# A change to a kernel

A Trainium2 kernel in raw Bass. Each change is traced through the code before it is run; then its result is given, and at the end why.

## The inputs

From the reference program:

~~~python
D_MODEL = 1024
BATCH = 1
SEQ = 512
DEPTH = 1
CHUNK = 64
Q_BLOCK = 128
SB_HEADS = 8
SB_HD = 64
SB_DIM = SB_HEADS * SB_HD
ML_HEADS = 4
ML_HD = 128
ML_DIM = ML_HEADS * ML_HD
CONV_W = 4
MEM_LEN = 256
MEM_HEADS = 4
MEM_HD = 128
MEM_DIM = MEM_HEADS * MEM_HD
N_BRANCH = 3
N_KEYS = 128
N_EXPERTS = N_KEYS * N_KEYS
PEER_HEADS = 8
PEER_QDIM = 256
PEER_HALF = PEER_QDIM // 2
PEER_TOPK = 16
PEER_BLOCK = 128
EPS = 1e-6
IN_COLS = 3 * SB_DIM + 3 * ML_DIM + 2 * ML_HEADS + ML_DIM + MEM_DIM + N_BRANCH * D_MODEL
kernel_name = "hybrid_stickbreak_mlstm_memxattn_peer"
_drawn_inputs = setup_inputs
def setup_inputs(seed: int = 0) -> dict:
    key = jax.random.key(seed)
    ks = jax.random.split(key, 26)
    def nrm(k, shape, scale):
        return jax.random.normal(k, shape, jnp.float32) * scale
    L = DEPTH
    return {
        "x": nrm(ks[0], (BATCH, SEQ, D_MODEL), 1.0),
        "mem": nrm(ks[1], (BATCH, MEM_LEN, D_MODEL), 1.0),
        "g_mix": 1.0 + nrm(ks[2], (L, D_MODEL), 0.1),
        "w_in": nrm(ks[3], (L, D_MODEL, IN_COLS), D_MODEL ** -0.5),
        "b_igate": nrm(ks[4], (L, ML_HEADS), 0.1),
        "b_fgate": 3.0 + nrm(ks[5], (L, ML_HEADS), 0.5),
        "conv_w": nrm(ks[6], (L, CONV_W, 2 * ML_DIM), 0.5),
        "conv_b": nrm(ks[7], (L, 2 * ML_DIM), 0.02),
        "ml_norm_g": 1.0 + nrm(ks[8], (L, ML_HD), 0.1),
        "mem_norm_g": 1.0 + nrm(ks[9], (L, D_MODEL), 0.1),
        "w_mem_kv": nrm(ks[10], (L, D_MODEL, 2 * MEM_DIM), D_MODEL ** -0.5),
        "q_norm_g": 1.0 + nrm(ks[11], (L, MEM_HD), 0.1),
        "k_norm_g": 1.0 + nrm(ks[12], (L, MEM_HD), 0.1),
        "w_sb_o": nrm(ks[13], (L, SB_DIM, D_MODEL), SB_DIM ** -0.5),
        "w_ml_o": nrm(ks[14], (L, ML_DIM, D_MODEL), ML_DIM ** -0.5),
        "w_mem_o": nrm(ks[15], (L, MEM_DIM, D_MODEL), MEM_DIM ** -0.5),
        "b_gate": nrm(ks[16], (L, N_BRANCH * D_MODEL), 0.1),
        "w_out": nrm(ks[17], (L, D_MODEL, D_MODEL), D_MODEL ** -0.5),
        "g_ffn": 1.0 + nrm(ks[18], (L, D_MODEL), 0.1),
        "w_peer_q": nrm(ks[19], (L, D_MODEL, PEER_HEADS * PEER_QDIM), D_MODEL ** -0.5),
        "peer_k1": nrm(ks[20], (L, PEER_HEADS, N_KEYS, PEER_HALF), PEER_HALF ** -0.5),
        "peer_k2": nrm(ks[21], (L, PEER_HEADS, N_KEYS, PEER_HALF), PEER_HALF ** -0.5),
        "peer_u": nrm(ks[22], (L, N_EXPERTS, D_MODEL), D_MODEL ** -0.5),
        "peer_v": nrm(ks[23], (L, N_EXPERTS, D_MODEL), 0.5),
    }
def setup_inputs(seed=0):
    import zlib
    import numpy as np
    out = dict(_drawn_inputs(seed))
    spreads = {}
    factors = {'b_igate': 64.0, 'conv_b': 3.348, 'q_norm_g': 3.16, 'k_norm_g': 3.259}
    for name, (base, spread) in spreads.items():
        noise = np.random.default_rng([zlib.crc32(name.encode()), seed]).standard_normal(out[name].shape)
        drawn = base * np.exp(spread * noise) if base else spread * noise
        out[name] = __import__('jax').numpy.asarray(drawn.astype(out[name].dtype))
    for name, factor in factors.items():
        out[name] = (out[name] * factor).astype(out[name].dtype)
    return out
~~~

## The kernel

This version passes the check below. Parts that the changes do not touch are left out, as marked.

~~~python
from contextlib import ExitStack
import concourse.bass as bass
import numpy as np
from concourse import mybir
F32 = mybir.dt.float32
F32R = mybir.dt.float32r
BF16 = mybir.dt.bfloat16
U32 = mybir.dt.uint32
ALU = mybir.AluOpType
ACT = mybir.ActivationFunctionType
AX = mybir.AxisListType
P = 128
T = 512
TT = T // P
D = 1024
KD = D // P
# ... lines 17 to 19 left out
MLH = 4
NH = 4
HD = 128
BANK = 512
CAUSAL_AT = [0, 512, 1024, 896]
CAUSAL = 1280
EPS = 1e-6
# ... lines 27 to 29 left out
NKEYS = 128
# ... lines 31 to 33 left out
BLK = 32
NBLK = T // BLK
CH = 4
NCH = NKEYS // CH
RING, N_PRE = 0, NKEYS
N_TOP, PER_BLOCK = 52, 12
# ... lines 40 to 58 stand in the diff
    if isinstance(value, int) and value <= 0:
        return
    eng.wait_ge(sem, value)
def build(nc, A, out, gates_dram, pre_dram, acts_dram):
    ctx = ExitStack()
    with ctx:
        def sb(name, cols, dt=F32, rows=P):
            return ctx.enter_context(nc.sbuf_tensor(name, [rows, cols], dt))
        def sem(name):
            return ctx.enter_context(nc.semaphore(name))
# ... lines 69 to 72 left out
        eps_col = sb("eps_col", 1)
        cols = sb("cols", NCOLS)
        qg_scaled = sb("qg_scaled", 1)
        bif = sb("bif", 2, rows=4)
        sums = sb("sums", 64)
        roots = sb("roots", 64)
        rstd = sb("rstd", 64)
# ... lines 80 to 83 left out
        def carve(name, at, size, dt=F32):
            assert at + size <= STORE, (name, at + size)
            with ExitStack() as held:
                if at:
                    held.enter_context(nc.sbuf_tensor("before_" + name, [P, at], F32))
                place[name] = held.enter_context(nc.sbuf_tensor(name, [P, size], dt))
            return place[name][:, :]
# ... lines 91 to 95 left out
        w_raw = carve("w_raw", 14336, 4096)
# ... lines 97 to 99 left out
        ml_v = carve("ml_v", 32768, TT * MLH * (HD + 1))
        ml_o = carve("ml_o", 34832, 2048)
        mem_q = carve("mem_q", 36880, 2048)
        y_sbT = carve("y_sbT", 38928, 2048)
# ... lines 104 to 109 stand in the diff
        tri_r = carve_r("tri_r", 50704, P)
        ones_r = carve_r("ones_r", 50832, P)
        mask = carve("mask", 50960, P)
# ... lines 113 to 133 left out
        junk = carve("junk", 43008, 1024)
# ... lines 135 to 149 left out
        iota_exp = carve("iota_exp", 17920, 128)
# ... lines 151 to 154 left out
        g_in = carve("g_in", 38912, 4096)
# ... lines 156 to 160 left out
        xr4 = parts(xT_r, KD, T)
        mr4 = parts(memT_r, KD, MEM)
        gr4 = parts(merged_r, KD, T)
        hr4 = parts(hT_r, KD, T)
        h3 = h_res.rearrange("p (t d) -> p t d", d=D)
        hs3 = h_scaled.rearrange("p (t d) -> p t d", d=D)
        xa3 = x_again.rearrange("p (t d) -> p t d", d=D)
        raw3 = w_raw.rearrange("p (s c) -> p s c", c=D)
        wr4 = w_r.rearrange("p (s w c) -> p s w c", s=2, w=2)
# ... lines 170 to 194 left out
        r_abs, r_f, r_lf, r_b, r_a, r_max, r_m, r_zero = (row(n) for n in range(8))
        r_all3 = r_all.rearrange("p (h t) -> p h t", t=T)
        S_X, S_Q, S_K, S_ML, S_H = 0, 6, 22, 30, 46
# ... lines 198 to 218 left out
        v2 = [v.rearrange("p (w c) -> p w c", w=2) for v in v_pairs]
        w2 = w_pairs.rearrange("p (s w t) -> p s w t", s=4, w=2)
        wf = w_f.rearrange("p (s t) -> p s t", t=T)
        g4 = g_in.rearrange("p (s b n t) -> p s b n t", s=2, b=NBLK, n=CH)
        as3 = act_stage.rearrange("p (s t) -> p s t", t=T)
        ai3 = act_in.rearrange("p (s t) -> p s t", t=T)
        stage4 = stage.rearrange("p (s k t) -> p s k t", s=2, t=BLK)
        e_bf = e_rows.bitcast(BF16).rearrange("p (n t) -> p n t", t=T)
        ohb = onehots.bitcast(BF16).rearrange("p (n a k t) -> p n a k t", n=7, a=GT // PAIR, t=PAIR)
        iota3 = iota_exp.bitcast(BF16).rearrange("p (k t) -> p k t", t=PAIR)
        ps = ctx.enter_context(nc.psum_tensor("ps", [P, 8 * BANK], F32))
# ... lines 230 to 236 stand in the diff
        squared, rooted, scaled = sem("squared"), sem("rooted"), sem("scaled")
        turned, xT_hi, xT_out, memT_hi, memT_out = (
            sem("turned"), sem("xT_hi"), sem("xT_out"), sem("memT_hi"), sem("memT_out"))
# ... lines 240 to 245 stand in the diff
        pre_back = [sem(f"pre_back{s}") for s in range(4)]
        y_hi, y_lo, m_hi, m_lo = sem("y_hi"), sem("y_lo"), sem("m_hi"), sem("m_lo")
# ... lines 248 to 263 left out
        h_rooted, h_normed, hT_done, hT_hi, hT_out = (
            sem("h_rooted"), sem("h_normed"), sem("hT_done"), sem("hT_hi"), sem("hT_out"))
# ... lines 266 to 274 left out
        g_read = [sem(f"g_read{s}") for s in range(2)]
# ... lines 276 to 279 left out
        down_done, tile_done, flushed, stored = sem("down_done"), sem("tile_done"), sem("flushed"), sem("stored")
# ... lines 281 to 288 left out
        def _(pool):
# ... lines 290 to 310 left out
            def low_ws(base, count):
                def four(o, m):
                    for q in range(m):
                        n = base + q
                        pool.wait_ge(w_hi_ready, o * 4 + (n + 1))
                        pool.tensor_tensor(wr4[:, n % 2, 1, :], raw3[:, n % 4, :], wr4[:, n % 2, 0, :].bitcast(F32),
                                           ALU.subtract).then_inc(w_lo_ready, 1)
                if count >= 4:
                    with pool.Fori(0, count // 4) as o:
# ... lines 320 to 322 left out
            low_ws(0, I_G + 18)
            for h in range(MLH):
                pool.wait_ge(e_ready, h + 1)
                keep_causal(ew[h], e_masked)
            low_ws(I_G + 18, ITEMS - I_G - 18)
            pool.iota(iota3, pattern=[[1, NKEYS], [0, PAIR]], base=0, channel_multiplier=0,
                      allow_small_or_imprecise_dtypes=True).then_inc(const_made, 1)
            for n in range(N_TOP):
                pool.wait_ge(u_hi, n + 1)
                pool.tensor_tensor(u2[n % 4][:, 1, :], u_raw[n % 4], u2[n % 4][:, 0, :].bitcast(F32),
                                   ALU.subtract).then_inc(u_lo, 1)
        @block.sync
# ... lines 335 to 343 stand in the diff
            sp.dma_start(bif[:, :], A["bif"]).then_inc(params_in, 16)
# ... lines 345 to 356 stand in the diff
                    loaded += 1
                if m == 1:
                    sp.wait_ge(max_out, 16)
                    sp.dma_start(r_all, acts_dram[0, 0:4, :].rearrange("h t -> (h t)").partition_broadcast(P)
                                 ).then_inc(max_in, 16)
# ... lines 362 to 372 left out
            sp.dma_start(xa3, A["x"].rearrange("(t p) d -> p t d", p=P)).then_inc(xa_in, 16)
            for p in range(4, 12):
                load_item(I_BR + p, (I_BR + p) % 4)
                load_pre(p)
# ... lines 377 to 383 stand in the diff
            load_items(I_PQ + 4, ITEMS)
            def load_u(n, s):
                if not isinstance(n, int) or n >= 4:
                    wait_low_u(sp, n - 4)
                sp.dma_start(u_raw[s], A["u"][n]).then_inc(u_in[s], 16)
# ... lines 389 to 398 stand in the diff
            sp.wait_ge(item_done, I_OUT)
            for n in range(2):
                load_u(n, n)
            sp.wait_ge(hT_done, KD)
# ... lines 403 to 420 left out
            with sp.Fori(1, NBLK // 4) as j:
                gate_blocks(j)
            sp.wait_ge(gate_done, T // GT)
            for s in range(2):
                sp.wait_ge(block_stored[s], 16 * NBLK // 2)
            for n in range(N_GATE, NKEYS):
# ... lines 427 to 440 stand in the diff
                    load_act((c + 1) * CH + q, q)
            load_four(0, 0)
            load_g(2, 0)
            for s in range(4):
                sp.wait_ge(act_stored[s], 16 * NKEYS // 4)
            load_four(1, 1)
            load_g(3, 1)
            with sp.Fori(1, NCH // 2 - 1) as j:
                for s in range(2):
# ... lines 450 to 459 stand in the diff
                return pe.transpose(dst, src, ident[0:rows_, 0:rows_])
            def take_item(n):
                pe.wait_ge(w_lo_ready, n + 1)
            def t_item(n, s, b, act, landed=None):
                take_item(n)
                for k in range(KD):
                    if landed is not None:
                        pe.wait_ge(landed, k + 1)
                    for ww, wa in PARTS:
                        ins = pe.matmul(bank(b), wr4[:, s, ww, k * P:(k + 1) * P], act[:, wa, k, :],
                                        start=k == 0 and ww + wa == 0, stop=k == KD - 1 and ww == 1)
                ins.then_inc(item_done, 1)
            def n_item(n, s, j, b0, act, tiles, landed=None):
                take_item(n)
                for k in range(2):
                    if landed is not None:
                        pe.wait_ge(landed, (2 * j + k) // 2 + 1)
# ... lines 477 to 491 left out
            for n in range(4):
                t_item(n, n % 2, n, xr4, landed=xT_out if n == 0 else None)
            pe.wait_ge(scaled, TT + MT)
            for k in range(KD):
# ... lines 496 to 498 left out
                ins.then_inc(turned, 1)
            with pe.Fori(1, I_IF // 4) as i:
# ... lines 501 to 509 stand in the diff
                elif b == 1:
                    pe.wait_ge(proj_out, I_IF)
                    pe.wait_ge(rows_made, 1)
                elif b >= 2:
                    pe.wait_ge(n_out, (b - 1) * TT)
                for j in range(4):
                    n = I_N + 4 * b + j
# ... lines 517 to 547 left out
            def half(h):
                return slice(SBD * h, SBD * h + SBD)
            def sb_scores(p):
# ... lines 551 to 555 left out
                for h in range(2):
                    for kt in range(TT):
                        ins = pe.matmul(causal(h, kt)[:, 0:P], ident_bf, mask_bf, start=False, stop=False,
                                        skip_group_check=True)
                ins.then_inc(z_ready, 1)
            def sb_suffix(h):
                for w, made in enumerate((keep_hi, keep_lo)):
                    pe.wait_ge(made, h + 1)
                    for kt in range(TT):
                        for k2 in range(kt, TT):
                            ins = pe.matmul(causal(h % 2, kt, k2), tri_r if k2 == kt else ones_r,
                                            part(lkr[w][h % 2], k2), start=False, stop=w == 1 and k2 == TT - 1,
                                            skip_group_check=True)
# ... lines 569 to 664 left out
            def branch(b):
                pe.wait_ge(y_lo, b + 1)
                for i in range(4):
                    n, b0 = I_BR + i, 2 * i
                    take_item(b * 4 + n)
                    if isinstance(b, int) and b == 0:
                        pe.wait_ge(*((mlT_out, 2), (mlT_out, MLH), (mpT_out, NH), (my_out, NH))[i])
# ... lines 672 to 684 left out
            for b in range(2):
                pe.wait_ge(br_used, 20 + 4 * b)
                for j in range(4):
                    n = I_OUT + 4 * b + j
                    if n < I_PQ - 1:
                        n_item(n, n % 2, j, 4 * b, gr4, TT, landed=m_lo if b == 0 else None)
            take_item(I_PQ - 1)
            for t in range(TT):
# ... lines 693 to 708 stand in the diff
                ins.then_inc(hT_done, 1)
            def key_scores(g, s):
                pe.wait_ge(pq_out, g + 1)
                at_least(pe, score_out, g - 1)
                for t in range(TT):
                    ins = pe.matmul(bank(4 + s % 2)[:, t * P:(t + 1) * P], qryT3[:, s, t * P:(t + 1) * P],
                                    keysT3[:, g, :] if isinstance(g, int) else keysT[:, bass.ds(g * NKEYS, NKEYS)],
                                    start=True, stop=True)
                ins.then_inc(score_done, 1)
            pe.wait_ge(keys_in, 16)
# ... lines 719 to 731 stand in the diff
                pe.wait_ge(list_ready, t + 1)
                at_least(pe, list_out, t)
                for n in range(3):
                    ins = turn(bank(2)[:, n * P:(n + 1) * P], lists[t % 2].out[:, n, :])
                ins.then_inc(list_turned, 1)
            def up(n, s, first=0, last=16):
                for i in range(first, last):
# ... lines 739 to 753 left out
            def down_tile(n, s, order=(0, 1, 2, 3)):
                pe.wait_ge(v_lo, n + 1)
                pe.wait_ge(w_lo, n + 1)
                for q in order:
                    if isinstance(n, int) and n == 0 and q == 0:
                        pe.wait_ge(gelu_done, NKEYS)
# ... lines 760 to 792 left out
            for n in range(1, CH):
                down_tile(n, n)
            with pe.Fori(1, NCH - 1) as c:
                for s in range(CH):
# ... lines 797 to 805 stand in the diff
            steps = [0]
            def link(ins):
                steps[0] += 1
                ins.then_inc(act_step, 1)
                act.wait_ge(act_step, steps[0])
# ... lines 811 to 816 left out
            for dst, src in ((tri_r, neg_tri[:, :]), (ones_r, neg_ones[:, :]), (ident_bf, ident[:, :]), (mask_bf, mask)):
                act.activation(dst, src, ACT.Copy).then_inc(sb_consts, 1)
            def root_x(i):
                act.activation(roots[:, i:i + 1], sums[:, i:i + 1], ACT.Sqrt, bias=eps_col[:, :],
                               scale=1.0 / D).then_inc(rooted, 1)
# ... lines 822 to 831 left out
            def mem_norm():
# ... lines 833 to 835 left out
                act.activation(roots[:, TT:S_Q], sums[:, TT:S_Q], ACT.Sqrt, bias=eps_col[:, :],
                               scale=1.0 / D).then_inc(rooted, 1)
            def high_w(n, q):
                act.wait_ge(w_in[q], (n // 4 + 1) * 16 if isinstance(n, int) else n * 4 + (16 - 4 * q))
                at_least(act, item_done, n - 1)
                act.activation(wr4[:, q % 2, 0, :], raw3[:, q, :], ACT.Copy).then_inc(w_hi_ready, 1)
# ... lines 842 to 844 left out
            for k in range(KD):
                act.wait_ge(turned, k + 1)
                act.activation(xr4[:, 0, k, :], bank(k), ACT.Copy,
                               scale=cols[:, C_MIX + k:C_MIX + k + 1]).then_inc(xT_hi, 1)
            for n in range(4):
                act.wait_ge(item_done, n + 1)
                act.activation(projT3[:, n, :], bank(n), ACT.Copy, scale=SBD ** -0.5).then_inc(proj_out, 1)
# ... lines 852 to 866 stand in the diff
                for j in range(4):
                    n = I_N + 4 * b + j + 2
                    high_w(n, n % 4)
# ... lines 870 to 934 left out
            def mem_exp(h):
                act.wait_ge(mmax_ready, h + 1)
                at_least(act, mpT_done, h - 1)
                for t in range(TT):
                    at = (h % 2) * 2 * BANK + t * MEM
                    d = 8 + (h % 2) * 4 + t
                    ins = act.activation(probs[h % 2][:, t * MEM:(t + 1) * MEM], ps[:, at:at + MEM], ACT.Exp,
                                         bias=den[:, (h % 2) * 4 + t:(h % 2) * 4 + t + 1], accum_out=den[:, d:d + 1])
# ... lines 943 to 946 left out
            for h in range(NH):
                act.wait_ge(mpT_done, h + 1)
                at_least(act, my_done, h - 1)
                act.activation(probsT[:, h % 2, :, :], bank(4, 2).rearrange("p (m t) -> p m t", t=T),
                               ACT.Copy).then_inc(mpT_out, 1)
# ... lines 952 to 955 left out
            for h in range(MLH):
                act.wait_ge(mlT_done, h + 1)
                act.activation(yT[1][:, h, :], bank(h), ACT.Copy, scale=cols[:, C_MLG:C_MLG + 1]).then_inc(mlT_out, 1)
            act.wait_ge(mlT_out, MLH)
            act.activation(y_r[:, 4096:6144], y_mlT, ACT.Copy).then_inc(y_hi, 1)
            act.wait_ge(my_out, NH)
            act.wait_ge(y_lo, 2)
            act.activation(y_r[:, 8192:10240], y_memT, ACT.Copy).then_inc(y_hi, 1)
# ... lines 964 to 967 left out
            def merged_hi(q):
                act.wait_ge(gated, 10 + 2 * q)
                act.activation(merged_r[:, q * D:(q + 1) * D], mergedT[:, q * D:(q + 1) * D], ACT.Copy).then_inc(m_hi, 1)
            with act.Fori(0, 2) as b:
                for i in range(4):
                    gate_of(b, i)
            for i in range(4):
                gate_of(2, i)
# ... lines 976 to 989 stand in the diff
                g_ = cols[:, C_FFN + k:C_FFN + k + 1]
                act.activation(hr4[:, 0, k, :], bank(k), ACT.Copy, scale=g_).then_inc(hT_hi, 1)
            def score_copy(g, s):
                act.wait_ge(score_done, g + 1)
                at_least(act, score_used, g - 1)
                act.activation(sc3[:, s % 2, :], bank(4 + s % 2), ACT.Copy).then_inc(score_out, 1)
            def high_u(n, s):
                act.wait_ge(u_in[s], (n - s) * 4 + 16 if isinstance(n, int) else n * 4 + (16 - 4 * s))
                at_least(act, u_done, n - 3)
                act.activation(u2[s][:, 0, :], u_raw[s], ACT.Copy, scale=KEEP).then_inc(u_hi, 1)
            def queries(i, last=False):
                for s in range(4):
                    act.wait_ge(item_done, i * 4 + (I_PQ + s + 1))
                    at_least(act, score_done, i * 4 + (s - 3))
                    act.activation(qryT3[:, s, :], bank(s), ACT.Copy).then_inc(pq_out, 1)
# ... lines 1005 to 1013 left out
            def gelu(n, s):
                act.wait_ge(u_done, n + 1)
                if not isinstance(n, int) or n >= 4:
                    act.wait_ge(act_stored[s], (n - s) * 4 if isinstance(n, int) else n * 4 - 4 * s)
# ... lines 1018 to 1031 left out
            def gate_copy(g, i):
                act.wait_ge(gate_done, g + 1)
                act.activation(stage4[:, i // 4 % 2, :, (i % 4) * GT:(i % 4 + 1) * GT],
                               bank(2 + 4 * (i % 2), 2).rearrange("p (q k) -> p k q", k=NKEYS),
                               ACT.Copy).then_inc(gate_out, 1)
# ... lines 1037 to 1051 left out
            def prepare(n, s):
                act.wait_ge(v_in[s], (n - s) * 4 + 16 if isinstance(n, int) else n * 4 + (16 - 4 * s))
                at_least(act, down_done, n - 3)
                act.activation(v2[s][:, 0, :], vr[:, s, :], ACT.Copy, scale=KEEP).then_inc(v_hi, 1)
                act.wait_ge(w_full, n + 1)
                act.activation(w2[:, s, 0, :], wf[:, s % 2, :], ACT.Copy, scale=1.0 / SPREAD).then_inc(w_hi, 1)
            act.wait_ge(gate_done, T // GT)
            for n in range(N_GATE, NKEYS):
# ... lines 1060 to 1068 stand in the diff
        @block.vector
        def _(dve):
            steps = [0]
            def link(ins):
                steps[0] += 1
                ins.then_inc(dve_step, 1)
                dve.wait_ge(dve_step, steps[0])
            dve.wait_ge(x_in[1], 16)
            dve.scalar_tensor_tensor(out=work[:, D:2 * D], in0=xs3[:, 1, :], scalar=1.0, in1=xs3[:, 1, :], op0=ALU.mult,
                                     op1=ALU.mult, accum_out=sums[:, 1:2]).then_inc(squared, 1)
            for i in range(TT):
                dve.wait_ge(rooted, i + 1)
                link(dve.reciprocal(rstd[:, i:i + 1], roots[:, i:i + 1]))
                dve.tensor_scalar(xs3[:, i, :], xs3[:, i, :], rstd[:, i:i + 1], None, ALU.mult).then_inc(scaled, 1)
            dve.wait_ge(params_in, 32)
            dve.tensor_scalar(qg_scaled[:, :], cols[:, C_QG:C_QG + 1], HD_SCALE, None, ALU.mult).then_inc(q_scaled, 1)
# ... lines 1085 to 1091 left out
            for i in range(MT):
                dve.tensor_scalar(mems3[:, i, :], mems3[:, i, :], rstd[:, TT + i:TT + i + 1], None,
                                  ALU.mult).then_inc(scaled, 1)
            for k in range(KD):
                g_ = cols[:, C_MEM + k:C_MEM + k + 1]
                dve.wait_ge(turned, KD + k // 2 * 2 + 2)
                src = bank(4 + k // 2)[:, k % 2 * MEM:(k % 2 + 1) * MEM]
                dve.tensor_scalar(mr4[:, 0, k, :], src, g_, None, ALU.mult).then_inc(memT_hi, 1)
# ... lines 1100 to 1103 left out
            def conv(g):
                dve.wait_ge(proj_out, 8 + g + 1)
# ... lines 1106 to 1108 left out
                link(dve.tensor_scalar(y_, x_, w[3], cols[:, C_CONVB + g:C_CONVB + g + 1], ALU.mult, ALU.add))
                for k in range(3):
                    lag = 3 - k
                    ins = dve.scalar_tensor_tensor(out=y_[:, lag:T], in0=x_[:, 0:T - lag], scalar=w[k],
                                                   in1=y_[:, lag:T], op0=ALU.mult, op1=ALU.add)
                    if k < 2:
# ... lines 1115 to 1122 stand in the diff
                                          op0=ALU.add, op1=ALU.subtract))
            link(dve.tensor_tensor_scan(r_max, r_a, r_a, 0.0, ALU.max, ALU.max))
            dve.tensor_tensor(r_m, r_b, r_max, ALU.add).then_inc(rows_made, 1)
            natural = [sb_v3, None, ml_o3, mem_q3]
            for b in range(4):
                conv(2 * b)
                conv(2 * b + 1)
                dve.wait_ge(item_done, I_N + 4 * b + 4)
# ... lines 1131 to 1139 left out
            dve.tensor_reduce(sums[:, S_Q:S_K], qk_squares[:, 0:2048].rearrange("p (g c) -> p g c", c=HD), AX.X,
                              ALU.add).then_inc(qk_squared, 1)
            def take_gate(m):
                dve.wait_ge(item_done, gate_at(m) + 1)
                at_least(dve, pre_stored[m % 2], m // 2 * 16)
                dve.tensor_scalar(pre_stage[:, (m % 2) * T:(m % 2 + 1) * T], bank(7),
                                  cols[:, C_BGATE + m:C_BGATE + m + 1], None, ALU.add).then_inc(pre_out, 1)
            def take_kv(t):
                dve.wait_ge(item_done, KV_AT[4 * (t // MT) + 3] + 1)
# ... lines 1149 to 1281 left out
            def gate_branch(b, i):
                dve.wait_ge(item_done, b * 4 + (I_BR + i + 1))
                dve.wait_ge(sig_done, b * 4 + (i + 1))
                for e in range(2):
                    g = 2 * i + e
                    g_ = gate_s3[:, i, e * T:(e + 1) * T]
                    dve.tensor_tensor(mergedT3[:, g, :] if b == 0 else g_, bank(g), g_, ALU.mult).then_inc(br_used, 1)
                if b == 0:
                    return
                for e in range(2):
# ... lines 1292 to 1294 left out
                    dve.tensor_tensor(m_, m_, g_, ALU.add).then_inc(gated, 1)
            def merged_lo(q):
                dve.wait_ge(m_hi, q + 1)
                dve.tensor_tensor(merged_r[:, 4096 + q * D:4096 + (q + 1) * D], mergedT[:, q * D:(q + 1) * D],
                                  merged_r[:, q * D:(q + 1) * D].bitcast(F32), ALU.subtract).then_inc(m_lo, 1)
# ... lines 1300 to 1308 left out
            def add_x(b, t):
                c_ = slice(b * BANK, (b + 1) * BANK)
                dve.tensor_tensor(h3[:, t, c_], bank(4 * b + t), xa3[:, t, c_], ALU.add).then_inc(h_out, 1)
            def norm_h(t):
# ... lines 1313 to 1322 stand in the diff
                else:
                    dve.wait_ge(item_done, I_OUT + 8)
# ... lines 1325 to 1328 left out
            for k in range(KD):
                g_ = cols[:, C_FFN + k:C_FFN + k + 1]
                dve.wait_ge(hT_hi, k + 1)
                dve.scalar_tensor_tensor(out=hr4[:, 1, k, :], in0=bank(k), scalar=g_, in1=hr4[:, 0, k, :].bitcast(F32),
                                         op0=ALU.mult, op1=ALU.subtract).then_inc(hT_out, 1)
            for k in range(KD):
                dve.wait_ge(hT_out, k + 1)
                dve.scalar_tensor_tensor(out=x2[:, k, :], in0=hr4[:, 1, k, :].bitcast(F32), scalar=SPREAD,
                                         in1=hr4[:, 0, k, :].bitcast(F32), op0=ALU.mult,
                                         op1=ALU.add).then_inc(x2_made, 1)
# ... lines 1339 to 1402 left out
            def take_lists(t):
                c_ = slice(t * P, (t + 1) * P)
# ... lines 1405 to 1423 left out
            def one_hots(g, i):
# ... lines 1425 to 1436 left out
                dve.tensor_tensor(ohb[:, 3 * s + 2], ohb[:, 6], rows_of(3), ALU.mult).then_inc(oh_ready, 1)
# ... lines 1438 to 1449 left out
            with dve.Fori(1, NBLK // 4) as j:
                gate_blocks(j)
            def prepare_four(c, par, first=0, last=CH):
# ... lines 1453 to 1459 stand in the diff
                                      ai3[:, s, :].rearrange("p (b t) -> p b t", t=BLK), g4[:, par, :, s, :],
                                      ALU.mult).then_inc(w_full, 1)
                    dve.wait_ge(v_hi, n + 1)
                    dve.tensor_tensor(v2[s][:, 1, :], vr[:, s, :], v2[s][:, 0, :].bitcast(F32),
                                      ALU.subtract).then_inc(v_lo, 1)
                    dve.wait_ge(w_hi, n + 1)
                    dve.scalar_tensor_tensor(out=w2[:, s, 1, :], in0=w2[:, s, 0, :].bitcast(F32),
                                             scalar=-KEEP * SPREAD, in1=wf[:, s % 2, :], op0=ALU.mult,
                                             op1=ALU.add).then_inc(w_lo, 1)
# ... lines 1469 to 1483 stand in the diff
    def cols(v):
        return v.reshape(-1, P).T
# ... lines 1486 to 1488 left out
    def n_blocks(w):
        k, b = w.shape[0] // P, w.shape[1] // BANK
# ... lines 1491 to 1495 left out
    par = [cols(f("g_mix")[0]), cols(f("mem_norm_g")[0]), cols(f("g_ffn")[0]), cols(f("b_gate")[0]), conv_w,
# ... lines 1497 to 1516 left out
def kernel(**inputs):
# ... lines 1518 to 1524 left out
    gates_dram = nc.dram_tensor("gates", (NBLK, P, NKEYS * BLK), F32, kind="Internal").ap()
# ... lines 1526 to 1530 left out
~~~

## The check

Each version is built for the chip and then run in the instruction-level simulator with its race detector on. The run must end, and the outputs must be finite and agree with the reference within bounds. A version can fail by a data race, a semaphore race, a deadlock, NaN or inf, wrong values, a read of memory that it has not written, or a refusal by the build. The simulator fills memory that was never written with NaN and refuses most reads of bytes that still belong to an earlier tile. The race detector takes semaphore waits and drains, with what follows from them, as order. Queue order serves between TensorE's matmuls and transposes, except in the row-tile case below; on another engine it does not order a compute instruction's write after an earlier compute instruction's read, whatever the distance. It also counts as data races, when nothing orders them, two engines on one PSUM bank and 32-partition quadrant, reads included; two matmuls from different row tiles of one tiling mode into one bank and quadrant; and two Pool instructions in which different Q7 cores both read or both write the same 16 partitions, the cores being counted from each operand's start partition. A wait on an engine's compute instruction covers its earlier compute instructions. Most reads of SBUF or PSUM bytes last written under another tensor's name are refused, padding included.

## Change 1, to the kernel above

~~~diff
--- before.py
+++ after.py
@@ -40,19 +40,22 @@
 N_GATE = N_TOP + PER_BLOCK * (NBLK // 4)
 PAIRS = SBH // 2
 MASKED = -1.0e30
+EARLY = (N_GATE + 8, N_GATE + 12, N_GATE + 16)
 SPREAD = 128.0
 KEEP = 1.0 - 1.0 / SPREAD
-I_T, I_IF, I_N, I_KV, I_G, I_BR, I_OUT, I_PQ = 0, 16, 18, 34, 42, 66, 78, 86
-ITEMS = 102
+I_T, I_IF, I_N, I_KV, I_G, I_BR, I_OUT, I_PQ = 0, 16, 17, 33, 41, 65, 77, 85
+ITEMS = 101
 PARTS = ((0, 0), (0, 1), (1, 0))
-KV_AT = (34, 35, 37, 38, 40, 41, 43, 44)
+KV_AT = (33, 34, 36, 37, 39, 40, 42, 43)
 GATES_IN_KV = 4
 def gate_at(m):
     return I_KV + 2 + 3 * m if m < GATES_IN_KV else I_G + m
 def weights_of(n):
     if n in KV_AT:
-        return I_KV + KV_AT.index(n)
-    return I_G + (n - I_KV - 2) // 3 if I_KV <= n < I_G + GATES_IN_KV else n
+        n = I_KV + KV_AT.index(n)
+    elif I_KV <= n < I_G + GATES_IN_KV:
+        n = I_G + (n - I_KV - 2) // 3
+    return n + 1 if n > I_IF else n
 EXP_AFTER, TURN_AFTER = (10, 20, 31, 42), (20, 32, 43, 49)
 C_MIX, C_MEM, C_FFN, C_BGATE, C_CONVW, C_CONVB, C_MLG, C_QG, C_KG, NCOLS = 0, 8, 16, 24, 48, 80, 88, 89, 90, 91
 def at_least(eng, sem, value):
@@ -104,6 +107,7 @@
         y_mlT = carve("y_mlT", 40976, 2048)
         y_memT = carve("y_memT", 43024, 2048)
         rows = carve("rows", 40976, 4096)
+        wf_raw = carve("wf_raw", 50192, KD * MLH)
         r_all = carve("r_all", 40976, 2048)
         work = carve("work", 45072, 5120)
         memT_r = carve_r("memT_r", 46096, 4096)
@@ -230,7 +234,7 @@
         def bank(b, n=1):
             return ps[:, b * BANK:(b + n) * BANK]
         const_set, const_made = sem("const_set"), sem("const_made")
-        max_out, max_in = sem("max_out"), sem("max_in")
+        max_out, max_in, if_in, f_row = sem("max_out"), sem("max_in"), sem("if_in"), sem("f_row")
         params_in, keys_in, xa_in = sem("params_in"), sem("keys_in"), sem("xa_in")
         x_in = [sem(f"x_in{i}") for i in range(TT)]
         mem_in = sem("mem_in")
@@ -240,6 +244,7 @@
         act_step, dve_step, pool_step = sem("act_step"), sem("dve_step"), sem("pool_step")
         w_in = [sem(f"w_in{s}") for s in range(4)]
         w_hi_ready, w_lo_ready, item_done = sem("w_hi_ready"), sem("w_lo_ready"), sem("item_done")
+        h_half, h_biased = sem("h_half"), sem("h_biased")
         proj_out, n_out, pq_out, h_out, out_tile = sem("proj_out"), sem("n_out"), sem("pq_out"), sem("h_out"), sem("out_tile")
         pre_out, sig_done, br_used, gated = sem("pre_out"), sem("sig_done"), sem("br_used"), sem("gated")
         pre_stored = [sem(f"pre_stored{s}") for s in range(2)]
@@ -335,9 +340,9 @@
         def _(sp):
             for i in range(TT):
                 sp.dma_start(xs3[:, i, :], A["x"][i * P:(i + 1) * P, :]).then_inc(x_in[i], 16)
-            def load_item(n, s):
+            def load_item(n, s, skip=0):
                 at_least(sp, w_lo_ready, n - 3)
-                w = weights_of(n) if isinstance(n, int) else n
+                w = weights_of(n) if isinstance(n, int) else n + skip
                 sp.dma_start(raw3[:, s, :], A["w"][w]).then_inc(w_in[s], 16)
             load_item(0, 0)
             sp.dma_start(cols[:, :], A["cols"]).then_inc(params_in, 16)
@@ -345,12 +350,19 @@
             for s in range(1, 4):
                 load_item(s, s)
             sp.dma_start(mems3, A["mem"].rearrange("(t p) d -> p t d", p=P)).then_inc(mem_in, 16)
-            with sp.Fori(1, (I_KV + 2) // 4) as i:
+            sp.dma_start(wf_raw.rearrange("p (k c) -> p k c", c=MLH),
+                         A["w"][I_IF + 1].rearrange("p (k c) -> p k c", c=P)[:, :, 0:MLH]).then_inc(if_in, 16)
+            with sp.Fori(1, I_IF // 4) as i:
                 for s in range(4):
                     load_item(i * 4 + s, s)
+            for s in range(4):
+                load_item(I_IF + s, s)
+            with sp.Fori((I_IF + 4) // 4, (I_KV - 1) // 4) as i:
+                for s in range(4):
+                    load_item(i * 4 + s, s, 1)
             sp.wait_ge(rows_made, 1)
             sp.dma_start(acts_dram[0, 0:4, :], r_max).then_inc(max_out, 16)
-            loaded = I_KV + 2
+            loaded = I_KV - 1
             for m in range(24):
                 while loaded <= gate_at(m) + 4:
                     load_item(loaded, loaded % 4)
@@ -377,7 +389,7 @@
             def load_items(first, last):
                 with sp.Fori((first - I_OUT) // 4, (last - I_OUT) // 4) as i:
                     for s in range(4):
-                        load_item(i * 4 + (I_OUT + s), (I_OUT + s) % 4)
+                        load_item(i * 4 + (I_OUT + s), (I_OUT + s) % 4, 1)
             load_items(I_OUT, I_PQ + 4)
             sp.wait_ge(h_out, 2 * TT)
             sp.dma_start(keysT3, A["keysT"]).then_inc(keys_in, 16)
@@ -389,10 +401,14 @@
             def load_v(n, s):
                 at_least(sp, v_lo, n - 3)
                 sp.dma_start(vr[:, s, :], A["v"][n]).then_inc(v_in[s], 16)
+            def part_of_g(c, s, b):
+                sp.dma_start(g_in[:, s * 2048:(s + 1) * 2048].rearrange("p (b n) -> p b n", b=NBLK)[:, b:b + NBLK // 2, :],
+                             gates_dram[b:b + NBLK // 2, :, bass.ds(c * CH * BLK, CH * BLK)].rearrange("b p n -> p b n")
+                             ).then_inc(g_read[s], 16)
             def load_g(c, s):
                 at_least(sp, w_full, (c - 1) * CH)
-                sp.dma_start(g_in[:, s * 2048:(s + 1) * 2048].rearrange("p (b n) -> p b n", b=NBLK), gates_dram[:, :, bass.ds(c * CH * BLK, CH * BLK)].rearrange(
-                    "b p n -> p b n")).then_inc(g_read[s], 16)
+                for b in range(0, NBLK, NBLK // 2):
+                    part_of_g(c, s, b)
             def load_act(n, s):
                 at_least(sp, w_full, n - 3)
                 sp.dma_start(ai3[:, s, :], acts_dram[n]).then_inc(act_back[s], 16)
@@ -427,14 +443,16 @@
                 if n + 4 < NKEYS:
                     load_u(n + 4, n % 4)
                 spill(n, n % 4)
-                if n >= NKEYS - 10 and n < NKEYS - 2:
-                    q = (n - (NKEYS - 10)) // 2
-                    if n % 2 == 0:
-                        load_v(q, q)
-                    else:
-                        load_act(q, q)
-                if n in (NKEYS - 10, NKEYS - 6):
-                    load_g((n - (NKEYS - 10)) // 4, (n - (NKEYS - 10)) // 4)
+                q = n - N_GATE
+                if q < 2:
+                    part_of_g(0, 0, q * NBLK // 2)
+                elif q < 14:
+                    if q % 3 == 2:
+                        load_v(q // 3, q // 3)
+                    elif q % 3 == 0:
+                        load_act(q // 3 - 1, q // 3 - 1)
+                elif q in (15, 17):
+                    part_of_g(1, 1, (q - 15) // 2 * NBLK // 2)
             def load_four(c, s):
                 for q in range(CH):
                     load_v((c + 1) * CH + q, q)
@@ -450,10 +468,14 @@
                     load_four(j * 2 + s, s)
                     load_g(j * 2 + (s + 2), s)
             load_four(NCH - 2, 0)
-            for t in range(TT):
+            for t in range(TT - 1):
                 sp.wait_ge(flushed, t + 1)
                 sp.dma_start(out[t * P:(t + 1) * P, :], h3[:, t, :]).then_inc(stored, 16)
-            sp.wait_ge(stored, 16 * TT)
+            for h in range(2):
+                c_ = slice(h * BANK, (h + 1) * BANK)
+                sp.wait_ge(flushed, TT + h)
+                sp.dma_start(out[(TT - 1) * P:TT * P, c_], h3[:, TT - 1, c_]).then_inc(stored, 16)
+            sp.wait_ge(stored, 16 * (TT + 1))
         @block.tensor
         def _(pe):
             def turn(dst, src, rows_=P):
@@ -501,9 +523,8 @@
                 for s in range(4):
                     pe.wait_ge(proj_out, i * 4 + (s - 3))
                     t_item(i * 4 + s, s % 2, s, xr4)
-            for g in range(2):
-                pe.wait_ge(proj_out, I_IF - 3 + g)
-                t_item(I_IF + g, g, g, xr4)
+            pe.wait_ge(proj_out, I_IF - 3)
+            t_item(I_IF, 0, 0, xr4)
             for b in range(4):
                 if b == 0:
                     pe.wait_ge(memT_out, KD)
@@ -693,16 +714,16 @@
                 for k in (6, 7):
                     for ww, wa in PARTS:
                         ins = pe.matmul(bank(4 + t), gr4[:, wa, k, t * P:(t + 1) * P],
-                                        wr4[:, 1, ww, (k - 6) * BANK:(k - 5) * BANK],
+                                        wr4[:, (I_PQ - 1) % 2, ww, (k - 6) * BANK:(k - 5) * BANK],
                                         start=False, stop=k == 7 and ww == 1, skip_group_check=True)
                 ins.then_inc(item_done if t == TT - 1 else out_tile, 1)
             for t in range(TT):
-                pe.wait_ge(h_normed, t + 1)
+                pe.wait_ge(h_normed, 2 * t + 1)
                 for k in range(4):
                     ins = turn(bank(k)[:, t * P:(t + 1) * P], hs3[:, t, k * P:(k + 1) * P])
                     if t == TT - 1:
                         ins.then_inc(hT_done, 1)
-            pe.wait_ge(h_out, 2 * TT)
+            pe.wait_ge(h_normed, 2 * TT)
             for k in range(4, KD):
                 for t in range(TT):
                     ins = turn(bank(k)[:, t * P:(t + 1) * P], hs3[:, t, k * P:(k + 1) * P])
@@ -719,13 +740,13 @@
             for n in range(4):
                 if n:
                     pe.wait_ge(hT_out, n + 1)
-                t_item(I_PQ + n, n % 2, n, hr4, landed=hT_out if n == 0 else None)
+                t_item(I_PQ + n, (I_PQ + n) % 2, n, hr4, landed=hT_out if n == 0 else None)
                 if n:
                     key_scores(n - 1, n - 1)
             with pe.Fori(1, 4) as i:
                 for s in range(4):
                     pe.wait_ge(pq_out, i * 4 + (s - 3))
-                    t_item(i * 4 + (I_PQ + s), s % 2, s, hr4)
+                    t_item(i * 4 + (I_PQ + s), (I_PQ + s) % 2, s, hr4)
                     key_scores(i * 4 + (s - 1), (s - 1) % 4)
             key_scores(15, 3)
             def turn_lists(t):
@@ -797,9 +818,16 @@
                     down_tile(c * CH + s, s)
             pe.wait_ge(v_lo, NKEYS)
             pe.wait_ge(w_lo, NKEYS)
-            for q in range(TT):
+            for q in range(TT - 1):
                 for s in range(CH):
                     ins = down(s, q, stop=s == CH - 1)
+                ins.then_inc(tile_done, 1)
+            for h in range(2):
+                for s in range(CH):
+                    for w in range(2):
+                        ins = pe.matmul(bank(2 * q + 2 + h), w2[:, s, w, (q + 1) * P:(q + 2) * P],
+                                        v2[s][:, w, h * BANK:(h + 1) * BANK],
+                                        start=False, stop=s == CH - 1 and w == 1, skip_group_check=True)
                 ins.then_inc(tile_done, 1)
         @block.scalar
         def _(act):
@@ -852,15 +880,24 @@
                 high_w(n + 2, (n + 2) % 4)
                 if n == 0:
                     mem_norm()
-            with act.Fori(1, I_IF // 4) as i:
+            def project(i, last=False):
                 for s in range(4):
                     act.wait_ge(item_done, i * 4 + (s + 1))
                     act.activation(projT[:, bass.ds((i * 4 + s) * T, T)], bank(s), ACT.Copy).then_inc(proj_out, 1)
+                    if last and s == 2:
+                        act.wait_ge(if_in, 16)
+                        act.wait_ge(w_in[I_IF % 4], (I_IF // 4 + 1) * 16)
+                        link(act.activation(raw3[:, I_IF % 4, :].rearrange("p (k c) -> p k c", c=P)[:, :, 32:32 + MLH],
+                                            wf_raw.rearrange("p (k c) -> p k c", c=MLH), ACT.Copy))
                     high_w(i * 4 + (s + 2), (s + 2) % 4)
-            high_w(I_N, I_N % 4)
+            with act.Fori(1, I_IF // 4 - 1) as i:
+                project(i)
+            project(I_IF // 4 - 1, last=True)
             high_w(I_N + 1, (I_N + 1) % 4)
             act.wait_ge(item_done, I_N)
-            link(act.activation(r_abs, bank(1)[0:4, :], ACT.Abs, bias=bif[:, 1:2]))
+            act.activation(r_zero, bank(0)[32:32 + MLH, :], ACT.Copy).then_inc(f_row, 1)
+            act.wait_ge(f_row, 1)
+            link(act.activation(r_abs, r_zero, ACT.Abs, bias=bif[:, 1:2]))
             link(act.activation(r_abs, r_abs, ACT.Exp, scale=-1.0))
             act.activation(r_abs, r_abs, ACT.Ln, bias=1.0).then_inc(if_ln, 1)
             for b in range(4):
@@ -976,14 +1013,23 @@
                 if i >= 1:
                     merged_hi(i - 1)
             merged_hi(3)
+            def square_h(b, t):
+                c_ = S_H + 4 * (1 - b) + t
+                act.wait_ge(h_out, b * TT + t + 1)
+                return act.activation(junk[:, 0:BANK], h3[:, t, b * BANK:(b + 1) * BANK], ACT.Square,
+                                      accum_out=sums[:, c_:c_ + 1])
             for n in range(I_OUT + 2, I_PQ + 2):
                 high_w(n, n % 4)
+                if n == I_OUT + 6:
+                    for t in range(TT - 1):
+                        link(square_h(0, t))
+                    square_h(0, TT - 1).then_inc(h_half, 1)
             link(act.activation(roots[:, 60:61], eps_col[:, :], ACT.Sqrt))
+            act.wait_ge(h_biased, 1)
             for t in range(TT):
                 c_ = slice(S_H + t, S_H + t + 1)
-                act.wait_ge(h_out, TT + t + 1)
-                link(act.activation(junk, h3[:, t, :], ACT.Square, accum_out=sums[:, c_]))
-                act.activation(roots[:, c_], sums[:, c_], ACT.Sqrt, bias=eps_col[:, :],
+                link(square_h(1, t))
+                act.activation(roots[:, c_], sums[:, c_], ACT.Sqrt, bias=sums[:, S_H + 8 + t:S_H + 9 + t],
                                scale=1.0 / D).then_inc(h_rooted, 1)
             for k in range(KD):
                 act.wait_ge(hT_done, k + 1)
@@ -1060,9 +1106,10 @@
                 gelu(n, n % 4)
                 if n + 3 < NKEYS:
                     high_u(n + 3, (n + 3) % 4)
-                if n >= NKEYS - 4 and n < NKEYS - 1:
-                    prepare(n - (NKEYS - 4), n - (NKEYS - 4))
-            prepare(3, 3)
+                if n in EARLY:
+                    prepare(EARLY.index(n), EARLY.index(n))
+                if n == NKEYS - 2:
+                    prepare(3, 3)
             with act.Fori(1, NCH) as c:
                 for s in range(CH):
                     prepare(c * CH + s, s)
@@ -1115,8 +1162,8 @@
                         link(ins)
                 ins.then_inc(conv_done, 1)
             dve.wait_ge(if_ln, 1)
+            link(dve.tensor_scalar(r_f, r_zero, bif[:, 1:2], 0.0, ALU.add, ALU.min))
             dve.memset(r_zero, 0.0)
-            link(dve.tensor_scalar(r_f, bank(1)[0:4, :], bif[:, 1:2], 0.0, ALU.add, ALU.min))
             link(dve.tensor_tensor(r_lf, r_f, r_abs, ALU.subtract))
             link(dve.tensor_tensor_scan(r_b, r_lf, r_zero, 0.0, ALU.add, ALU.add))
             link(dve.scalar_tensor_tensor(out=r_a, in0=bank(0)[0:4, :], scalar=bif[:, 0:1], in1=r_b,
@@ -1313,10 +1360,15 @@
                 c_ = slice(S_H + t, S_H + t + 1)
                 dve.wait_ge(h_rooted, t + 1)
                 link(dve.reciprocal(rstd[:, c_], roots[:, c_]))
-                dve.tensor_scalar(hs3[:, t, :], h3[:, t, :], rstd[:, c_], None, ALU.mult).then_inc(h_normed, 1)
+                for b in range(2):
+                    half = slice(b * BANK, (b + 1) * BANK)
+                    dve.tensor_scalar(hs3[:, t, half], h3[:, t, half], rstd[:, c_], None, ALU.mult).then_inc(h_normed, 1)
             dve.wait_ge(item_done, I_OUT + 4)
             for t in range(TT):
                 add_x(0, t)
+            dve.wait_ge(h_half, 1)
+            dve.tensor_scalar(sums[:, S_H + 8:S_H + 12], sums[:, S_H + 4:S_H + 8], 1.0 / D, EPS, ALU.mult,
+                              ALU.add).then_inc(h_biased, 1)
             for t in range(TT):
                 if t < TT - 1:
                     dve.wait_ge(out_tile, t + 1)
@@ -1453,7 +1505,7 @@
                 for s in range(first, last):
                     n = c * CH + s
                     if s == 0:
-                        dve.wait_ge(g_read[par], c * 8 + (16 - 8 * par))
+                        dve.wait_ge(g_read[par], c * 16 + (32 - 16 * par))
                     dve.wait_ge(act_back[s], c * 16 + 16)
                     at_least(dve, w_lo, n - 1)
                     dve.tensor_tensor(wf[:, s % 2, :].rearrange("p (b t) -> p b t", t=BLK),
@@ -1469,15 +1521,23 @@
             dve.wait_ge(gate_out, T // GT)
             for n in range(N_GATE + 1, NKEYS):
                 low_u(n, n % 4)
-            prepare_four(0, 0)
+                if n - 3 in EARLY:
+                    i = EARLY.index(n - 3)
+                    prepare_four(0, 0, i, i + 1)
+            prepare_four(0, 0, 3)
             prepare_four(1, 1)
             with dve.Fori(1, NCH // 2) as j:
                 for i in range(2):
                     prepare_four(j * 2 + i, i)
-            for q in range(TT):
+            for q in range(TT - 1):
                 dve.wait_ge(tile_done, q + 1)
                 dve.scalar_tensor_tensor(out=h3[:, q, :], in0=bank(2 * q, 2), scalar=SPREAD, in1=h3[:, q, :],
                                          op0=ALU.mult, op1=ALU.add).then_inc(flushed, 1)
+            for h in range(2):
+                c_ = slice(h * BANK, (h + 1) * BANK)
+                dve.wait_ge(tile_done, TT + h)
+                dve.scalar_tensor_tensor(out=h3[:, TT - 1, c_], in0=bank(2 * TT - 2 + h), scalar=SPREAD,
+                                         in1=h3[:, TT - 1, c_], op0=ALU.mult, op1=ALU.add).then_inc(flushed, 1)
 def layouts(I):
     def f(n):
         return np.asarray(I[n])
~~~

### Trace

1. Hunks in order.
 - Constants: item 17 goes, later bases and `KV_AT` drop by 1, `weights_of` adds 1 past `I_IF`; `EARLY` = (108, 112, 116).
 - `wf_raw`, columns 50192 to 50224; semaphores `if_in`, `f_row`, `h_half`, `h_biased`.
 - Sync: `skip` in `load_item`, f-gate DMA, loop split, `load_items`, `part_of_g`, new spill schedule, last output tile in halves.
 - TensorE: one gate item, slot parities, `h_normed` waits, last down tile by half.
 - ScalarE: `project`, f row, `square_h`, early `prepare`.
 - VectorE: `r_f` from `r_zero`, `norm_h` halves, `h_biased`, `g_read` counts, early `prepare_four`, last flush by half.

2. Weight numbers. Items 0..16 give 0..16. Item 17 gives 18, the old `I_N`. Item 33 is `KV_AT[0]`: 33, then 34, the old first KV weight. Item 35: 41 + 0, then 42, the old `I_G`. `gate_at` gives 35, 38, 41, 44, the gaps in `KV_AT`; item 45 gives 46. Item 100 gives 101. All match.

3. Are all items loaded, in slot n % 4? 0..3, then `Fori(1, 4)` 4..15, then 16..19, then `Fori(5, 8)` with skip 1: 20..31. `loaded` = 32, and gate 23 (item 64) loads through 68 = I_BR+3; then I_BR+4..11 = 69..76. `load_items(77, 89)` runs i = 0..2, items 77..88; (89, 101) runs i = 3..5, items 89..100. Slot (77+s) % 4 equals n % 4. Complete.

4. Can the `rows_made` wait in sync starve anything? Item 31 needs `w_lo_ready` 28, so the high part of item 27, so `item_done` 26. TensorE passes b == 1 only with `rows_made`, which needs item 16 and earlier ones. No cycle.

5. The f gate. The DMA reads `[:, :, 0:MLH]` of each 128-column block of weight 17, 8 by 4 elements; the old rows came from `bank(1)[0:4]`, so these are the columns wanted. ScalarE in `project(3, last=True)`, s == 2, waits `if_in` 16 and `w_in[0]` 80 (items 0, 4, 8, 12, 16), copies into columns 32..35 of each block of raw slot 0, links, then does `high_w(16, 0)`. Pool's low part waits `w_hi_ready` 17, which covers the patch; item 20 refills the slot only after `w_lo_ready` 17. Matmul output rows 32..35 of bank 0 become the f gate. The ending column of `work` and `memT_r` is 50192 and `tri_r` starts at 50704, so no printed carve meets `wf_raw`; lines 113 to 133 are left out.

6. High parts: `project` ends at 15+2 = 17, then `high_w(18)`, then the b loop from 19. No item skipped. Low parts: 59, then 42, total 101. The first count now leaves a remainder of 3; its handling is in left-out lines 320 to 322, though the second count already had remainder 2.

7. Is `r_zero` safe as a holding row? ScalarE copies bank 0 rows 32..35 into it after `item_done` 17, waits `f_row`, and Abs reads it under link. VectorE waits `if_ln`, reads it into `r_f` under link, then memsets. The linked `r_lf` instruction comes after the memset and its wait covers it, so the scan reads zeros. TensorE writes the low banks again only behind `rows_made`. The start at partition 32 is a quadrant start. Closed.

8. Slot parities. Highs go to n % 2. Item 84 uses slot 0 by `(I_PQ - 1) % 2`; PQ items use `(I_PQ + n) % 2`, and adding 4i keeps parity. The branch's slot expression is in left-out lines 672 to 684.

9. Half sums. VectorE `add_x(0, t)` needs `item_done` 81. ScalarE reaches I_OUT+6 = 83, whose high needs `item_done` 82, then squares banks' results into sums 50..53 and raises `h_half`. VectorE then writes 54..57 as s/D+EPS. Does this deadlock? `add_x(0)` needs no item beyond 80; item 84 waits for ScalarE to finish squares, which wait only on `add_x(0)`. No cycle. Final root: (second sum)/D + bias, equal to the old value. Junk writes: the linked Sqrt covers the unlinked last square before `square_h(1, 0)`. The earlier junk write shares columns with `y_mlT`, `y_memT`, `rows` and `r_all`, all last read by then; hidden neighbours are not checked.

10. `h_normed`: 2 per tile. TensorE waits 2t+1 for k < 4, columns 0..511, correct. The second phase waits 8, which covers all halves; banks 4..7 were read by `add_x(1, t)`, and `h_rooted` 4 needs `h_out` 8, so removing the `h_out` wait loses nothing.

11. `g_read`. Each chunk adds 32. VectorE waits c*16+(32-16*par): c=0 gives 32; c=1, 32; c=2, 64; c=31, 512 = 16 loads of 32. No wait sits between the two halves, so each is a full count. DMAs of the next chunk in a slot follow `w_full`. No count can be met by the wrong pair.

12. Spill schedule, q = n-100. q 0, 1: blocks 0 and 8; q 2, 5, 8, 11: v 0..3; q 3, 6, 9, 12: act 0..3; q 15, 17: chunk 1, blocks 0 and 8. All gates are in DRAM by the `block_stored` waits. Is `acts_dram[0]` ordered before its read at n=103? `gelu(100)` waited `act_stored[0]` 400, 25 stores, and the spills follow gelu, so yes.

13. Early prepares: cycle? ScalarE at 108 does `high_u(111)`, then `prepare(0)`, waiting `w_full` 1. VectorE does `low_u(111)`, then needs g, act 0 and v 0, issued by sync at n ≤ 103, which needs only gelu up to 103. 112 needs sync n ≤ 106; 116 needs n ≤ 109. `prepare(3)` at 126 needs `w_full` 4, made after `low_u(127)`, whose high came at 124. No cycle. Does `v2`, `w2` or `wf` share bytes with `u2` or `u_raw`, still active at 108? The carves are left out; the printed lines show no overlap. `vr`, `act_in` and `g_in` were already filled beside the live u stream.

14. Tail. q ends at 2; banks `2*q+2+h` = 6, 7, columns (q+1)*P = 384, both w products, as the scaling algebra needs. `tile_done` reaches 5, `flushed` 5, `stored` 80; waits are 4, 5 and 80. VectorE reads bank 6 while TensorE writes bank 7: different banks.

15. Weighing: counts, slots and cycles close. The riskiest new access is the early fill of `v2`, `w2` and `wf`; its data and handshakes close by `w_full`, `v_hi`, `w_hi`, and only unprinted placement could break it. The forecast is a pass.

Verdict before the run: it passes the check (chance of passing: 80 in 100).

### Result

The version failed with a data race.

~~~text
RaceCondition: Single-core race (core 0)
WRITE(iota_exp) without proper synchronization with prior op READ(w_raw) which is Pool instruction #131, but this WRITE is only synchronized with Pool instructions through #130.
Prior Instruction I-144 :  PL TensorTensor wait:S[w_hi_ready]>=100 out=[dt.float32r@w_r_set+3072:[[4096, 128], [1, 1024]]] in=[dt.float32@w_raw_set+3072:[[4096, 128], [1, 1024]], dt.float32@w_r_set+2048:[[4096, 128], [1, 1024]]] op=AluOpType.subtract  update:S[w_lo_ready]++1
Current Instruction I-147 :  PL Iota out=[dt.bfloat16@iota_exp_set:[[256, 128], [1, 256]]] pattern=[[1, 128], [0, 2]] base=0 channel_multiplier=0  update:S[const_made]++1
~~~

## Trying a fix

The message pairs the prior Pool subtraction I-144, the low part of item 99 (`w_hi_ready` 100, reading `w_raw` slot 3, columns 17408 to 18432), with the current `Iota` I-147, which writes `iota_exp`, columns 17920 to 18048. Queue order on Pool does not cover this write after a read. Order came through the last item: `high_w(n)` waits `item_done` n-1, so item n-2 is multiplied and its low part made. Formerly the last item, 101, covered item 99. With `ITEMS = 101` the last, 100, covers only item 98: Pool #130, not #131. A repair must order `Iota` after the read of item 99. A wait of Pool on `w_lo_ready` at `ITEMS` does so whatever slot comes last, and keeps `iota_exp` in place.

~~~diff
--- before.py
+++ after.py
@@ -331,4 +331,5 @@
                 keep_causal(ew[h], e_masked)
             low_ws(I_G + 18, ITEMS - I_G - 18)
+            pool.wait_ge(w_lo_ready, ITEMS)
             pool.iota(iota3, pattern=[[1, NKEYS], [0, PAIR]], base=0, channel_multiplier=0,
                       allow_small_or_imprecise_dtypes=True).then_inc(const_made, 1)
~~~

All 101 increments of `w_lo_ready` come from Pool instructions ahead of the new wait, so it is met without a cycle and covers every earlier Pool read, item 99 included. It moves no address and no count. The risk left is a later fault that this stop hid: the early fills of `g_in`, `v2` and `w2`, whose neighbours are partly unprinted, or the split last tile. The printed handshakes of those close, so a pass is likely. Chance of passing: 83 in 100.

The patched version passed the check.

The run confirms that `pool.wait_ge(w_lo_ready, ITEMS)` cures the fault for the check and that no hidden fault followed; the patched version was not run on a chip. "A repair must order `Iota` after the read of item 99" is too strict: placing `iota_exp` outside `w_raw` could also serve. A count of 100 reaches item 99; `ITEMS` also makes the iota wait for item 100's low part. No part of the change is given up.

## Why change 1 failed

The rule that decides is the check's: on Pool, queue order does not cover a write after an earlier read, at any distance. Before the change, `at_least(act, item_done, n - 1)` and `take_item` protected the iota by chance. The GPSIMD reference in the Trainium skill says each core starts the next instruction after finishing its own share; both instructions cover 128 partitions, so each core overwrites only what it has read.

On a chip. Only the checker objects to this; by the code and the pages no harm to the result on a chip follows (not run).

The trace in hindsight. Step 6 went past the fault. It counted "Low parts: 59, then 42, total 101" and asked only whether every part runs, not what follows the last one on Pool. The removed item was taken to carry data and counts, not ordering. The printed carves and the wait chain at the new last item were enough to find it.

In step 11, "No wait sits between the two halves" is false for chunks 0 and 1: their halves are issued in different turns of the spill loop, and the later turn's `load_u` waits between them. The counts still hold, because VectorE waits for both halves and the next chunk in a slot is loaded only behind `w_full`.

Step 15 named the fill of `v2`, `w2` and `wf` as the riskiest access; the iota was not weighed. The run of the patched version reported no fault there, and it keeps that code.

To carry over. When a change removes an item from a ring of slots, find what later overwrites the ring's bytes and rerun the wait chain at the new last item. The removed item's wait may have been the only thing ordering that write after the final read of its slot.
